# A change to a kernel

A Trainium2 kernel in raw Bass. Each change is traced through the code before it is run; then its result is given, and at the end why.

## The inputs

From the reference program:

~~~python
D_MODEL = 1024
BATCH = 1
SEQ = 256
DEPTH = 2
N_MIXERS = 4
ALPHA = (2 * DEPTH) ** 0.25
BETA = (8 * DEPTH) ** -0.25
LN_EPS = 1e-5
ML_HEADS = 4
ML_DV = D_MODEL // ML_HEADS
ML_DK = ML_DV // 2
ML_CHUNK = 64
ML_IN = 2 * ML_HEADS * ML_DK + 2 * D_MODEL + 4 * ML_HEADS
GLA_HEADS = 4
GLA_DK = D_MODEL // 2 // GLA_HEADS
GLA_DV = D_MODEL // GLA_HEADS
GLA_RANK = 16
GLA_TAU = 16.0
GLA_CHUNK = 32
GLA_IN = 2 * GLA_HEADS * GLA_DK + 2 * D_MODEL + 2 * GLA_RANK
LRU_WIDTH = D_MODEL
LRU_BLOCKS = 4
LRU_BW = LRU_WIDTH // LRU_BLOCKS
CONV_WIDTH = 4
LRU_C = 8.0
LRU_IN = 2 * LRU_WIDTH
MLA_HEADS = 8
MLA_NOPE = 128
MLA_ROPE = 64
MLA_DV = 128
MLA_Q_RANK = 384
MLA_KV_RANK = 256
MLA_IN = MLA_Q_RANK + MLA_KV_RANK + MLA_ROPE
ROPE_THETA = 10000.0
Q_BLOCK = 128
N_EXPERTS = 16
EXPERT_FF = 1024
CAPACITY_FACTOR = 2
N_MLSTM = (DEPTH - 0 + N_MIXERS - 1) // N_MIXERS
N_GLA = (DEPTH - 1 + N_MIXERS - 1) // N_MIXERS
N_LRU = (DEPTH - 2 + N_MIXERS - 1) // N_MIXERS
HEAD_DIM = 64
def setup_inputs(seed=0):
    out = dict(first_inputs(seed))
    for name, value in second_inputs(seed + 1).items():
        if name != "x":
            out[name + "_2"] = value
    for name, value in third_inputs(seed + 2).items():
        if name != "x":
            out[name + "_3"] = value
    return out
def setup_inputs(seed=0):
    import zlib
    import numpy as np
    out = dict(_drawn_inputs(seed))
    spreads = {}
    factors = {'mlstm_norm_g': 3.41,
     'gla_norm_g': 3.893,
     'l0_norm_g_2': 4.005,
     'l0_nsa_gate_b_2': 5.298,
     'l0_cmp_pe_k_2': 8.0,
     'mem_norm_g_2': 8.0,
     'pool_scale_3': 2.822,
     'c_w_in_3': 5.794,
     'c_w_out_3': 5.714,
     'rel_bias_3': 8.0,
     'final_norm_3': 2.789}
    for name, (base, spread) in spreads.items():
        noise = np.random.default_rng([zlib.crc32(name.encode()), seed]).standard_normal(out[name].shape)
        drawn = base * np.exp(spread * noise) if base else spread * noise
        out[name] = jnp.asarray(drawn.astype(out[name].dtype))
    for name, factor in factors.items():
        out[name] = (out[name] * factor).astype(out[name].dtype)
    return out
~~~

## The kernel

This version passes the check below. Parts that the changes do not touch are left out, as marked.

~~~python
import math
from contextlib import ExitStack, contextmanager
import numpy as np
import concourse.bass as bass
from concourse import mybir
F32 = mybir.dt.float32
F32R = mybir.dt.float32r
I32 = mybir.dt.int32
ALU = mybir.AluOpType
ACT = mybir.ActivationFunctionType
AX = mybir.AxisListType.X
P = 128
T = 256
TT = T // P
D = 1024
DC = D // P
BANK = 512
# ... lines 18 to 24 left out
NEG = -1e30
# ... lines 26 to 34 left out
E, CAP, FF = 16, 2 * T // 16, 1024
QUADS = E * CAP // P
EQ = P // CAP
HD = 64
# ... lines 39 to 71 left out
    own = np.where(p[None, :] <= p[:, None], 0.0, NEG)
# ... lines 73 to 122 left out
        self.small = self.place("small", [P, 768])
        self.small_i = self.place("small_integers", [P, 2], I32)
        self.keep = self.work[:, 4608:5120]
        self.ps = ctx.enter_context(nc.psum_tensor("accumulators", [P, 8, BANK], F32))
# ... lines 127 to 130 left out
        self.block = None
# ... lines 132 to 135 left out
        self.late = None
# ... lines 137 to 144 left out
        self.units, self.pieces = [], []
# ... lines 146 to 158 left out
        self.columns, self.column_start = {}, 488
# ... lines 160 to 165 left out
    def const(self, name, shape=None, rows=P):
        a, n = self.layout[name]
        v = self.cst[0:rows, a:a + n]
        return v
# ... lines 170 to 172 left out
        after = self.free_at[slot]
# ... lines 174 to 199 left out
        after = [free(k) for k in (slot, slot + 1)]
# ... lines 201 to 206 left out
        first, end = stream.ends(u)
# ... lines 208 to 296 left out
        entries, before = self.entries, self.stages - 1
# ... lines 298 to 330 left out
    def __init__(self, n, stream, unit, start, size, buffer, after):
        self.n, self.stream, self.unit, self.start, self.size, self.buffer, self.after = n, stream, unit, start, size, buffer, after
    def raw(self):
        return self.stream.slot(self.unit)[:, self.start:self.start + self.size]
    def high(self):
        return self.stream.m.highs_r[:, self.buffer, 0:self.size]
# ... lines 337 to 341 left out
    def __init__(self, m, units, sizes=(), pairs=0, extra=()):
        self.pairs, self.extra = pairs, extra
        self.m, self.parts, self.n, self.begin = m, units, len(units), m.use_count
        self.slots, self.full, self.end, self.pieces = [], [], [], []
        for u, parts in enumerate(units):
            if u in extra:
                slot, full, end, pieces = m.add_extra(self, u)
            elif u < pairs:
                slot, full, end, pieces = m.add_pair(self, u)
            else:
                slot, full, end, pieces = m.add_unit(self, u, parts, sizes[u] if sizes else ())
            self.slots.append(slot)
            self.full.append(full)
            self.end.append(end)
            self.pieces.append(pieces)
        m.queue.append(self)
# ... lines 358 to 365 left out
    def load(self, sp, u, part=None):
# ... lines 367 to 400 left out
class ColumnStream(Stream):
    def __init__(self, m, w, columns):
        units, sizes, self.first, self.per, self.step, self.widths = [], [], [], [], [], []
# ... lines 404 to 439 left out
    units = [[(lambda slot: slot.rearrange("p (c n) -> p c n", c=2), wv[:, c:c + 2, :])] for c in range(0, rows // P, 2)]
# ... lines 441 to 443 left out
    units = [[(lambda slot: slot, w[q, a, e])] for q in range(QUADS) for w in ws for a in range(DC // 4) for e in range(EQ)][:-EQ]
    rows = wd.rearrange("(q e) (p c) n -> q c e p n", e=EQ, p=P)[QUADS - 1]
# ... lines 446 to 452 left out
    units = [[(lambda slot: slot.rearrange("p (c n) -> p c n", c=DC), w[:, :, u * T:(u + 1) * T])] for u in range(D_FF // T) for w in ws]
# ... lines 454 to 457 left out
        last = pe.matmul(out, left[a], right[b], start=(start and i == 0), stop=(stop and i == 2), **kw)
    return last
def chain(eng, sem, start=0):
    done = [start]
    def link(ins):
        done[0] += 1
        ins.then_inc(sem, 1)
        eng.wait_ge(sem, done[0])
    return link
def bview(ap, axis, n):
    u = ap.unsqueeze(axis)
    shape = list(u.shape)
    shape[axis] = n
# ... lines 471 to 477 stand in the diff
        self.warm = m.small[:, 12:13]
        self.together = 4
    names = ("answered", "residual", "squares", "again", "mean_ready", "std_ready", "steps", "diagonal_ready", "turned", "scalar_moved", "vector_moved",
             "gain_loaded", "normed", "stored", "warmed")
    def half(self, t, h):
# ... lines 483 to 493 stand in the diff
                sp.wait_ge(s["normed"], t + 1)
                sp.dma_start(self.out[0, t * P:(t + 1) * P, :], self.m.x[:, t, :]).then_inc(s["stored"], 16)
            sp.wait_ge(s["stored"], 16 * TT)
    def tensor(self, pe, s):
        if self.gain is not None:
# ... lines 499 to 504 left out
    def residual(self, dve, s, acc, add, last, t, h):
# ... lines 506 to 510 left out
        dve.scalar_tensor_tensor(self.half(t, h), acc(t, h), by, self.half(t, h), ALU.mult, ALU.add).then_inc(s["residual"], 1)
    def warm_root(self, act, s):
        act.activation(self.warm, self.m.const("ones")[:, 0:1], ACT.Sqrt).then_inc(s["warmed"], 1)
    def scalar(self, act, s):
        gain = self.m.columns[self.gain] if self.gain is not None else None
        def square(t, h):
            act.wait_ge(s["residual"], 2 * t + h + 1)
            act.activation(self.spare(t, h), self.half(t, h), ACT.Square, scale=D ** -0.5, accum_out=self.sums[:, 0, t, h:h + 1]).then_inc(s["squares"], 1)
# ... lines 519 to 522 left out
        def high(t, c):
            act.wait_ge(s["turned"], (DC * t + c) // 2 + 1)
            act.activation(self.m.xT_r[:, c, 0, t * P:(t + 1) * P], self.turn(t, c), ACT.Copy, scale=gain[:, c:c + 1]).then_inc(s["scalar_moved"], 1)
# ... lines 526 to 551 left out
    def vector(self, dve, s, acc, add, last):
        gain = self.m.columns[self.gain] if self.gain is not None else None
        self.means = 0
        link = chain(dve, s["steps"])
        def residual(t, h):
            self.residual(dve, s, acc, add, last, t, h)
        def factor(r, t):
            if r == 0:
                dve.wait_ge(s["squares"], 2 * t + 2)
            else:
                dve.wait_ge(s["again"], 2 * t + 2)
            f = self.rstd[:, r, t:t + 1]
            dve.tensor_scalar(f, self.sums[:, r, t, 0:1], self.sums[:, r, t, 1:2], self.eps, ALU.add, ALU.add).then_inc(s["mean_ready"], 1)
            self.means += 1
            dve.wait_ge(s["std_ready"], self.means)
            link(dve.reciprocal(f, f))
            return f
        def diagonal(f, t):
            dve.tensor_scalar(self.diagonal[t], self.m.const("ident"), f, None, ALU.mult).then_inc(s["diagonal_ready"], 1)
        def normed(t):
# ... lines 572 to 578 stand in the diff
                                     self.m.xT_r[:, c, 0, t * P:(t + 1) * P].bitcast(F32), ALU.mult, ALU.subtract).then_inc(s["vector_moved"], 1)
        if self.gain is not None:
            self.m.xT_made = lambda pe, c: pe.wait_ge(s["vector_moved"], DC + c // self.together * self.together + self.together)
        residual(0, 0)
        residual(0, 1)
        if self.final is not None:
# ... lines 585 to 593 left out
        else:
            diagonal(factor(0, 0), 0)
            residual(1, 0)
            residual(1, 1)
# ... lines 598 to 600 left out
            diagonal(factor(0, 1), 1)
        for t in range(TT):
# ... lines 603 to 630 stand in the diff
        for t in range(TT):
            last = pe.matmul(m.ps[:, 6, t * P:(t + 1) * P], m.const("ones"), self.diagonal[t], start=True, stop=True)
        last.then_inc(spread, 1)
        pe.sem_inc(m.entered, 1)
        m.late = None
    def moved(self, dve, spread, spread_moved):
        dve.wait_ge(spread, 1)
# ... lines 638 to 709 stand in the diff
        link(dve.tensor_scalar(self.halved, self.factor, 0.5, None, ALU.mult))
# ... lines 711 to 718 left out
class LnTail:
    def __init__(self, m, layer, i, norm, into, scratch=None, eps=1e-5, gain=None):
        self.gain = gain
        self.m, self.norm, self.into, self.scratch, self.eps = m, norm, into, scratch, eps
        self.rows = m.norm_rows[i]
# ... lines 724 to 726 left out
        self.rstd, self.shift, self.warm = m.small[:, 28:30], m.small[:, 30:32], m.small[:, 32:33]
# ... lines 728 to 744 left out
    def half(self, t, h):
        return self.m.x[:, t, h * BANK:(h + 1) * BANK]
# ... lines 747 to 752 left out
    def both(self, c):
        return self.m.ps[:, 4 + c // 2, c % 2 * T:c % 2 * T + T]
# ... lines 755 to 770 stand in the diff
                pe.wait_ge(s["scalar_moved"], 2)
            else:
                pe.wait_ge(s["vector_moved"], 2)
# ... lines 774 to 784 left out
        ident = m.const("ident")
# ... lines 786 to 800 left out
    def scalar(self, act, s):
# ... lines 802 to 805 left out
        def normed(t, h):
            act.wait_ge(s["shift_ready"], t + 1)
            act.activation(self.half(t, h), self.place(t, h), ACT.Identity, scale=self.rstd[:, t:t + 1],
                           bias=self.shift[:, t:t + 1]).then_inc(s["scalar_normed"], 1)
# ... lines 810 to 839 left out
        self.link = link = chain(dve, s["router_steps"])
# ... lines 841 to 846 left out
        link, sums = self.link, self.m.ps[:, 4, 0:2 * E]
        dve.wait_ge(s["router_summed"], 1)
        link(dve.tensor_copy(self.offset, sums[:, E:2 * E]))
        dve.scalar_tensor_tensor(self.weights, bview(sums[:, 0:E], 1, DC), -1.0 / D, self.weights, ALU.mult, ALU.add).then_inc(s["router_centred"], 1)
# ... lines 851 to 867 left out
    def normed(self, dve, s, residual=None):
# ... lines 869 to 885 left out
        def factor(t):
# ... lines 887 to 901 left out
                dve.tensor_copy(m.xT[:, 2 * k:2 * k + 2, :], self.bank_of(k)).then_inc(s["vector_moved"], 1)
# ... lines 903 to 936 left out
class Out:
    def __init__(self, m, stream, chunks, lhs, tail, bank=0, hidden=None):
        self.m, self.stream, self.chunks, self.lhs, self.tail, self.bank, self.hidden = m, stream, chunks, lhs, tail, bank, hidden
        tail.bank = (bank + 4) % 8
# ... lines 941 to 946 left out
    def product(self, pe, i, t, h, last=False):
# ... lines 948 to 950 left out
    def chunk(self, pe, i, order=(0, 1), before=None):
        self.begin(pe, i)
        for t in order:
            if before:
                before(i, t)
# ... lines 956 to 962 stand in the diff
        for h in range(2):
            self.product(pe, a, 0, h)
        if ready:
            ready()
# ... lines 967 to 972 stand in the diff
            self.product(pe, b, 1, h, True).then_inc(m.used if h == 1 else answered, 1)
# ... lines 974 to 981 left out
    def vector(self, dve, s, add=1.0):
        self.m.lows(dve, self.stream.last_piece() + 1 + AHEAD)
        self.tail.vector(dve, s, self.place, add, lambda eng: self.stream.wait_used(eng, self.stream.n - 1))
class JoinedOut:
    def __init__(self, m, stream, chunks, lhs, tail):
        self.m, self.stream, self.chunks, self.tail = m, stream, chunks, tail
        self.names = ["out_" + n for n in tail.names]
        self.out = Out(m, stream, chunks, lhs, tail)
    def own(self, s):
        return {n: s["out_" + n] for n in self.tail.names}
    def sync(self, sp, s, rows_free):
        self.stream.fill(sp, 0)
        rows_free(sp)
        self.tail.sync(sp, self.own(s))
        self.stream.fill(sp, self.stream.n)
# ... lines 997 to 1003 stand in the diff
        self.tail.warm_root(act, self.own(s))
        self.tail.scalar(act, self.own(s))
    def vector(self, dve, s):
        self.m.lows(dve, self.stream.last_piece() + 1)
        self.tail.vector(dve, self.own(s), self.out.place, 1.0, lambda eng: self.stream.wait_used(eng, self.stream.n - 1))
# ... lines 1009 to 1041 left out
def mlstm(m, in_stream, out_stream, tail):
# ... lines 1043 to 1054 left out
    rows = w[0:H, 4096:4096 + 4 * T].rearrange("p (d k t) -> p d k t", d=2, k=2)
# ... lines 1056 to 1058 left out
    stats, mv, rstd = ([m.small[:, 64 + 18 * h + a:64 + 18 * h + a + n] for h in range(H)] for a, n in ((0, 12), (12, 4), (16, 2)))
    ident, ones = m.const("ident"), m.const("ones")
    masks = m.cst[:, m.layout["neg_fwd"][0]:m.layout["neg_fwd"][0] + 4 * T].rearrange("p (d n) -> p d n", d=2)[:, :, 0:P]
    assert m.layout["neg_causal"][0] == m.layout["neg_fwd"][0] + 2 * T
    gain = m.columns["mlstm_norm_g"]
# ... lines 1064 to 1066 left out
    spread = m.ps[:, 5, :].rearrange("p (d t) -> p d t", d=2)
# ... lines 1068 to 1072 left out
    def turned(h, c):
        return m.ps[:, 4 + h, c * T:c * T + T]
# ... lines 1075 to 1082 left out
    joined = JoinedOut(m, out_stream, DC, lambda c, t: [x[:, t * P:(t + 1) * P] for x in chunk(c)], tail)
# ... lines 1084 to 1309 left out
                dve.tensor_tensor(h_acc[h], h_acc[h], o[h // 2][:, :, h % 2 * ML_DV:(h % 2 + 1) * ML_DV], ALU.mult).then_inc(s["gated"], 1)
# ... lines 1311 to 1381 left out
def moe(m, stream, layer, routed, tail, after_rows, under=None):
# ... lines 1383 to 1400 left out
    ident, ones = m.const("ident"), m.const("ones")
# ... lines 1402 to 1407 left out
    sums = (2, 6)
# ... lines 1409 to 1416 left out
    tail.then = stream_after(m, stream)
# ... lines 1418 to 1448 left out
                row_steps(m, pool, s["rows_done"], m.norms, m.norm_rows[1])
# ... lines 1450 to 1705 left out
def gla(m, in_stream, out_stream, tail):
    LOW, Q, K, V, Z = 0, 1, 2, 3, 5
    H, DK, DV, R = 4, P, 2 * P, GLA_RANK
# ... lines 1709 to 1721 left out
    stats, mv, rstd = ([m.small[:, 64 + 18 * h + a:64 + 18 * h + a + n] for h in range(H)] for a, n in ((0, 12), (12, 4), (16, 2)))
    ident, ones = m.const("ident"), m.const("ones")
    gain, bias = m.columns["gla_norm_g"], m.columns["gla_gate_b"]
# ... lines 1725 to 1731 left out
    def turned(h, c):
        return m.ps[:, 4 + h, c * T:c * T + T]
# ... lines 1734 to 1746 left out
    joined = JoinedOut(m, out_stream, DC, lambda c, t: [x[:, t * P:(t + 1) * P] for x in chunk(c)], tail)
    experts = stream_after(m, out_stream)
    tail.early = True
# ... lines 1750 to 1973 left out
                dve.tensor_tensor(h_acc[h], h_acc[h], z[h // 2][:, :, h % 2 * DV:(h % 2 + 1) * DV], ALU.mult).then_inc(s["gated"], 1)
# ... lines 1975 to 2030 left out
    def __init__(self, m, a, rows, tiles):
        self.m, self.a, self.rows, self.tiles = m, a, rows, tiles
        w = m.work
        self.bias = m.small[0:32, 56:56 + HEADS]
        self.line, self.bucket = w[0:HEADS, 3328:3840], w[0:32, 3840:4096]
        self.mem = m.arena[:, 5120:7168].rearrange("p (t n) -> p t n", t=TT)
        self.pieces = m.arena[:, 5120:7168].rearrange("p (k c n) -> p k c n", k=2, c=2)
        self.weights = [a[k].rearrange("(c p) n -> p c n", p=P) for k in ("l1_w_mem_kv_2", "l0_w_mem_kv_2")]
        self.late, self.early = w[:, 1024:2048], w[:, 5120:6144]
        self.kept = m.arena[:, 12288:13312]
        self.sin, self.cos, self.k, self.pos = (w[:, x:y] for x, y in ((0, 512), (512, 1024), (1024, 1536), (1536, 1792)))
        self.pos_i = m.place("positions", [P, T], I32, m.at["work"] + 4 * 2048)
        self.attn = [m.arena[:, 11520 + T * i:11520 + T * (i + 1)] for i in range(2)]
        self.ret = [m.keep[:, T * i:T * (i + 1)] for i in range(2)]
        self.ss = m.small[:, 54:56]
        self.gain = m.columns["mem_norm_g"]
    def half(self, c):
        return self.m.ps[:, c % 4 // 2, c % 2 * T:c % 2 * T + T]
# ... lines 2049 to 2133 left out
    def normed(self, dve, s):
        dve.wait_ge(s["squares"], TT)
        dve.tensor_scalar(self.ss, self.ss, 1.0 / D, 1e-6, ALU.mult, ALU.add).then_inc(s["mean_ready"], 1)
        dve.wait_ge(s["root_ready"], 1)
        link = chain(dve, s["angle_steps"])
        link(dve.reciprocal(self.ss, self.ss))
        for t in range(TT):
            dve.tensor_scalar(self.mem[:, t, :], self.mem[:, t, :], self.ss[:, t:t + 1], None, ALU.mult).then_inc(s["scaled"], 1)
# ... lines 2142 to 2152 left out
        link = chain(dve, s["angle_steps"], 1)
# ... lines 2154 to 2160 left out
        for part in (TURN, TURN_LOW, TURN_LAST):
# ... lines 2162 to 2172 left out
    def __init__(self, m, stream, kinds, places, cos=None, sin=None, tmp=None, half=(), late=None):
        self.m, self.stream, self.kinds, self.places, self.late = m, stream, kinds, places, late
        self.cos, self.sin, self.tmp, self.half = cos, sin, tmp, half
        self.scalar_count = [sum((k in self.SCALAR) + (k in ("half_silu", "late_row_silu")) for k in kinds[:u + 1]) for u in range(len(kinds))]
        self.vector_count = [sum(k in self.VECTOR for k in kinds[:u + 1]) for u in range(len(kinds))]
        self.swap_count = [sum(k == "swapped" for k in kinds[:u + 1]) for u in range(len(kinds))]
        self.rotated_count = [sum(k in ("swapped", "paired") for k in kinds[:u + 1]) for u in range(len(kinds))]
# ... lines 2180 to 2202 left out
            def turned(i):
                return three(pe, self.block(u, i), [y[:, i * P:(i + 1) * P] for y in w], x, first and i % 2 == 0, last_one, skip_group_check=True)
# ... lines 2205 to 2266 left out
        rows = slice(0, HD) if (u, h) in self.half else slice(None)
        zz, turned, t = z[rows, 2 * h:2 * h + 2, :], banks[rows, h, :].rearrange("p (i t) -> p i t", i=2), self.tmp[rows, 0:2, :]
# ... lines 2269 to 2318 left out
    def __init__(self, m, diagonal, rows_of, eps=1e-6):
        self.m, self.rows_of, self.eps = m, rows_of, eps
        self.diagonal = [diagonal[:, t * P:(t + 1) * P] for t in range(TT)]
        self.factor, self.sums = m.small[:, 300:302], m.small[:, 302:306].rearrange("p (t h) -> p t h", t=TT)
# ... lines 2323 to 2348 left out
    def __init__(self, q, k, v, rows, gate, high, low, causal=True, out=((6, 384), (7, 384)), own=None, compressed=None):
        self.q, self.k, self.v, self.rows, self.gate, self.high, self.low = q, k, v, rows, gate, high, low
        self.causal, self.out, self.own, self.compressed = causal, out, own, compressed
# ... lines 2352 to 2362 left out
    def __init__(self, m, units, L, PT, compressed_scores=None, compressed_turned=None, scale=HD ** -0.5):
        self.m, self.units, self.L, self.PT, self.scale = m, units, L, PT, scale
        self.flat, self.ct = compressed_scores, compressed_turned
        self.cs = [x.rearrange("p (t s) -> p t s", t=TT)[:, :, 0:NCMP] for x in compressed_scores or ()]
        self.least = [m.small[:, 24 * p:24 * p + 6] for p in range(2)]
        self.sums = [m.small[:, 24 * p + 6:24 * p + 12] for p in range(2)]
        self.exps, self.limited, self.weighed = [0], [0], [0]
        for u in units:
            self.exps.append(self.exps[-1] + (6 if u.compressed else 4))
            self.limited.append(self.limited[-1] + (5 if u.compressed else 4 if u.causal else 1))
            self.weighed.append(self.weighed[-1] + (5 if u.compressed else 4))
# ... lines 2374 to 2506 left out
    def high(self, act, s, i):
        u = self.units[i]
        rows = self.out_rows(u)
        act.wait_ge(s["gated"], i + 1)
        act.copy(u.high[rows], u.gate[rows]).then_inc(s["high"], 1)
# ... lines 2512 to 2530 left out
def even_layer(m, in_stream, out_stream, a, kvm, cos, sin, tiles_stored):
# ... lines 2532 to 2552 left out
    def half(x, b):
        return x[b * HD:(b + 1) * HD]
# ... lines 2555 to 2577 left out
    def of_chunk(c):
        return 2 * c + 2 if c < 4 else c + 5
    with m.stage("even", *proj.names, *heads.names, *tail.names, *late.names, "pe_turned", "pe_moved", "products_summed", "hidden", "constant_ready", "hidden_ready", "made", "keys_ready",
# ... lines 2581 to 2592 left out
        def _(pe):
# ... lines 2594 to 2663 left out
            heads.score(pe, s, apart)
            chunk(7)
# ... lines 2666 to 2672 stand in the diff
            def between(u, k):
                if (u, k) == (0, 3):
                    late.scalar(act, s, s["flat_zeroed"])
# ... lines 2676 to 2793 left out
def memory_pair(kvm, z, halves, c, out):
    both = [slice(0, HD), slice(HD, P)]
    return Pair([z[rows, c, :] for rows in both], [kvm[rows, c, :] for rows in both],
                lambda b, k: kvm[:, 2 + k, (2 * c + b) * HD:(2 * c + b + 1) * HD], both, z[:, 2 + c, :], halves[:, c, :], halves[:, 2 + c, :], causal=False, out=out)
def odd_layer(m, in_stream, out_stream, a, kvm, cos, sin):
    H = RET_HEADS
# ... lines 2800 to 2805 left out
    late = m.late
# ... lines 2807 to 2816 left out
    rstd, shift = m.small[:, 76:78], m.small[:, 78:80]
# ... lines 2818 to 2821 left out
    ident = m.const("ident")
# ... lines 2823 to 2829 stand in the diff
        own = {n: s["out_" + n] for n in tail.names}
# ... lines 2831 to 2840 left out
        def _(pe):
# ... lines 2842 to 2897 left out
            def answered(i, t):
# ... lines 2899 to 2902 left out
            for i in range(len(chunks) - 2):
                product.chunk(pe, i, (1, 0) if i == 0 else (0, 1), answered)
# ... lines 2905 to 2911 stand in the diff
            def normed(h):
                act.wait_ge(s["var_ready"], h + 1)
                act.activation(rstd, rstd, ACT.Sqrt).then_inc(s["std_ready"], 1)
                act.wait_ge(s["shift_ready"], h + 1)
                for t in range(TT):
                    act.activation(v[h][:, t, :], m.ps[:, 5 + t, :], ACT.Identity, scale=rstd[:, t:t + 1],
                                   bias=shift[:, t:t + 1]).then_inc(s["normed"], 1)
# ... lines 2919 to 3013 left out
def ffn(m, gu_stream, down_stream, tail):
# ... lines 3015 to 3019 left out
    late = m.late
    def half(k, u):
        return hT[:, k, 2 * u:2 * u + 2, :].rearrange("p c t -> p (c t)")
    def bank(u, part, f):
        return u % 2 * 4 + part * 2 + f
    def sides(u, part):
        acc = m.ps[:, bank(u, part, 0):bank(u, part, 0) + 2, :]
# ... lines 3027 to 3033 stand in the diff
            tail.sync(sp, s)
# ... lines 3035 to 3037 left out
        def _(pe):
            for u in range(n):
                for part in range(2):
                    pieces = gs.pieces[2 * u + part]
                    if u >= 2:
                        if part == 0:
                            pe.wait_ge(s["gate_summed"], u - 1)
# ... lines 3045 to 3048 left out
                    for c in range(DC):
# ... lines 3050 to 3055 left out
                        for f in range(2):
                            high, low = (x[:, f * P:(f + 1) * P] for x in w)
                            acc = m.ps[:, bank(u, part, f), :]
                            pe.matmul(acc, high, m.xT_r[:, c, :, :].rearrange("p k t -> p (k t)"), start=(c == 0), stop=False, skip_group_check=True)
# ... lines 3060 to 3066 stand in the diff
            out.hidden = hidden
# ... lines 3068 to 3074 stand in the diff
            def rounded(u):
                act.wait_ge(s["hidden"], u + 1)
                act.copy(half(0, u), prod[:, u % 2, :]).then_inc(s["hidden_high"], 1)
            for u in range(n):
                m.highs(act, gs.piece(4 * u + 2 + LEAD))
# ... lines 3080 to 3085 stand in the diff
                act.wait_ge(s["scaled"], u + 1)
                act.activation(gate[:, u % 2, :], gate[:, u % 2, :], ACT.Silu).then_inc(s["silu_out"], 1)
# ... lines 3088 to 3091 left out
                if u >= 2:
                    act.wait_ge(s["hidden_low"], u - 1)
                act.copy(two(prod, u), sides(u, 1)[0]).then_inc(s["up_copied"], 1)
# ... lines 3095 to 3098 left out
        def _(dve):
# ... lines 3100 to 3102 left out
            for u in range(n):
# ... lines 3104 to 3106 left out
                dve.wait_ge(s["gate_copied"], u + 1)
                dve.tensor_tensor(two(gate, u), sides(u, 0)[1], two(gate, u), ALU.add).then_inc(s["gate_summed"], 1)
                dve.wait_ge(s["gate_summed"], u + 1)
                dve.tensor_tensor(two(gate, u), two(gate, u), bview(late.rows_of, 1, 2), ALU.mult).then_inc(s["scaled"], 1)
                m.lows(dve, gs.piece(4 * u + 4 + LEAD) - 1)
                dve.wait_ge(s["up_copied"], u + 1)
                dve.tensor_tensor(two(prod, u), sides(u, 1)[1], two(prod, u), ALU.add).then_inc(s["up_summed"], 1)
                dve.wait_ge(s["silu_out"], u + 1)
                dve.wait_ge(s["up_summed"], u + 1)
                dve.tensor_tensor(prod[:, u % 2, :], gate[:, u % 2, :], prod[:, u % 2, :], ALU.mult).then_inc(s["hidden"], 1)
# ... lines 3117 to 3122 stand in the diff
    GATE, VALUE, POOLED = 0, 1, 2
    PAD = CONV_K - 1
    OFF = 16
# ... lines 3126 to 3140 left out
    late = m.late
# ... lines 3142 to 3146 left out
    stats, mv, rstd = m.small[:, 80:92], m.small[:, 92:96], m.small[:, 96:98]
# ... lines 3148 to 3159 left out
    with m.stage("pool_conv", *proj.names, *("out_" + n for n in tail.names), "spread", "spread_moved", "pool_w_loaded", "conv_w_loaded", "cw_copied", "cw_spread",
# ... lines 3161 to 3163 left out
        own = {n: s["out_" + n] for n in tail.names}
# ... lines 3165 to 3197 left out
        def _(pe):
# ... lines 3199 to 3241 left out
            pe.wait_ge(s["normed"], 1)
            pe.wait_ge(s["pool_low"], C)
            for c in range(C):
                for t in range(TT):
                    last = pe.transpose(second(c)[:, t * P:(t + 1) * P], tn[:, t, c * P:(c + 1) * P], ident)
            last.then_inc(s["back_turned"], 1)
            chunk(3)
# ... lines 3249 to 3255 stand in the diff
            for u in range(3):
                for k in range(4):
# ... lines 3258 to 3282 left out
        def _(dve):
            link = chain(dve, s["steps"])
            def gated(half):
# ... lines 3286 to 3307 left out
            for g in range(C):
                sums = lv[g + 1][:, 0, OFF:]
# ... lines 3310 to 3344 left out
    def __init__(self, m, units, L, PT, bias, left_out, tiles):
        super().__init__(m, units, L, PT)
        self.bias, self.left_out, self.tiles = bias, left_out, tiles
# ... lines 3348 to 3370 left out
    def high(self, act, s, i):
        u = self.units[i]
        act.wait_ge(s["summed"], i + 1)
        act.copy(u.high.rearrange("p (t n) -> p t n", t=TT), self.sums_out(u)).then_inc(s["high"], 1)
# ... lines 3375 to 3380 left out
def selected_attention(m, in_stream, out_stream, tiles, tail):
# ... lines 3382 to 3410 left out
    with m.stage("selected", *proj.names, *heads.names, *("out_" + n for n in tail.names), "index_scores", "relu_out", "index_steps", "index_used", "index_spread", "keys_moved", "weights_moved", joined=True) as (block, s):
# ... lines 3412 to 3424 left out
        def _(pe):
# ... lines 3426 to 3477 left out
            def chunk(c):
                pe.wait_ge(s["gated"], c + 1)
                out.chunk(pe, c, (0, 1), banks_free)
            for i in range(early, len(units)):
# ... lines 3482 to 3485 left out
                heads.turn(pe, s, i)
                if i < len(units) - 1:
# ... lines 3488 to 3494 stand in the diff
            def relu(h):
                act.wait_ge(s["index_scores"], h + 1)
# ... lines 3497 to 3608 left out
def third_block(m, q, a, rows, tiles, out):
    scratch = m.work[:, 4096:4352]
# ... lines 3611 to 3621 left out
USED = ["x", "mlstm_w_in", "mlstm_gate_b", "mlstm_norm_g", "mlstm_w_out", "gla_w_in", "gla_gate_w", "gla_gate_b",
        "gla_norm_g", "gla_w_out", "moe_router", "moe_w_gate", "moe_w_up", "moe_w_down", "ln_g", "ln_b",
        "mem_2", "positions_2", "l0_norm_g_2", "l0_w_in_2", "l0_nsa_gate_b_2", "l0_cmp_pe_k_2", "l0_cmp_w1_k_2",
        "l0_cmp_w2_k_2", "l0_cmp_pe_v_2", "l0_cmp_w1_v_2", "l0_cmp_w2_v_2", "l0_w_mem_kv_2", "l0_w_out_2", "l1_norm_g_2",
        "l1_w_in_2", "l1_w_mem_kv_2", "l1_w_out_2", "mem_norm_g_2", "final_norm_g_2",
        "ffn1_norm_3", "ffn1_w_gate_3", "ffn1_w_up_3", "ffn1_w_down_3", "mix_norm_3", "ffn2_norm_3", "ffn2_w_gate_3",
        "ffn2_w_up_3", "ffn2_w_down_3", "ab_w_in_3", "pool_w_3", "pool_scale_3", "conv_w_3", "conv_b_3", "conv_ln_g_3",
        "conv_ln_b_3", "ab_w_out_3", "c_w_in_3", "c_w_out_3", "rel_bias_3", "final_norm_3"]
# ... lines 3630 to 3636 stand in the diff
def permuted_columns(a):
    return [(f"{k}p_{layer}", a[k][layer, 0]) for k in ("ln_g", "ln_b") for layer in range(DEPTH)]
def streams(m, a):
    ColumnStream(m, a["mlstm_w_in"][0], MLSTM_UNITS)
    rows_stream(m, a["mlstm_w_out"][0], D)
# ... lines 3642 to 3660 left out
def begin(m, x, gate_b):
    ident = m.const("ident")
    def pair(t, c):
        return m.ps[:, 4 * t + c // 2, 0:2 * P].rearrange("p (c n) -> p c n", c=2)
# ... lines 3665 to 3729 left out
def kernel(**inputs):
# ... lines 3731 to 3742 left out
    consts = nc.dram_tensor("constants_dram", table.shape, F32, kind="ExternalInput").ap()
    out = nc.dram_tensor("out_dram", (1, T, D), F32, kind="ExternalOutput").ap()
    rows = nc.dram_tensor("bias_rows", (HEADS, 2 * T), F32, kind="Internal").ap()
    tiles = nc.dram_tensor("bias_tiles", (HEADS, TT, P, T), F32, kind="Internal").ap()
# ... lines 3747 to 3749 left out
~~~

## The check

Each version is built for the chip and then run in the instruction-level simulator with its race detector on. The run must end, and the outputs must be finite and agree with the reference within bounds. A version can fail by a data race, a semaphore race, a deadlock, NaN or inf, wrong values, a read of memory that it has not written, or a refusal by the build. The simulator fills memory that was never written with NaN and refuses most reads of bytes that still belong to an earlier tile. The race detector takes semaphore waits and drains, with what follows from them, as order. Queue order serves between TensorE's matmuls and transposes, except in the row-tile case below; on another engine it does not order a compute instruction's write after an earlier compute instruction's read, whatever the distance. It also counts as data races, when nothing orders them, two engines on one PSUM bank and 32-partition quadrant, reads included; two matmuls from different row tiles of one tiling mode into one bank and quadrant; and two Pool instructions in which different Q7 cores both read or both write the same 16 partitions, the cores being counted from each operand's start partition. A wait on an engine's compute instruction covers its earlier compute instructions. Most reads of SBUF or PSUM bytes last written under another tensor's name are refused, padding included.

## Change 1, to the kernel above

~~~diff
--- before.py
+++ after.py
@@ -471,7 +471,7 @@
     return u.to_broadcast(shape)
 class RmsTail:
     def __init__(self, m, scratch, gain=None, final=None, rows=None, out=None, eps=1e-6):
-        self.m, self.gain, self.final, self.rows, self.out, self.eps = m, gain, final, rows, out, eps
+        self.m, self.gain, self.final, self.gain_rows, self.out, self.eps = m, gain, final, rows, out, eps
         self.diagonal = [scratch[:, t * P:(t + 1) * P] for t in range(TT)]
         self.sums = m.small[:, 0:8].rearrange("p (r t h) -> p r t h", r=2, t=TT)
         self.rstd = m.small[:, 8:12].rearrange("p (r t) -> p r t", r=2)
@@ -483,11 +483,13 @@
         return self.m.x[:, t, h * BANK:(h + 1) * BANK]
     def turn(self, t, c):
         return self.m.ps[:, (self.bank + 4 * t) % 8 + c // 2, c % 2 * P:c % 2 * P + P]
+    def first(self, pe, s):
+        pass
     def spare(self, t, h):
         return self.m.ps[:, (self.bank + 4) % 8 + 2 * t + h, :]
     def sync(self, sp, s):
         if self.final is not None:
-            sp.dma_start(self.rows, self.final.partition_broadcast(P)).then_inc(s["gain_loaded"], 16)
+            sp.dma_start(self.gain_rows, self.final.partition_broadcast(P)).then_inc(s["gain_loaded"], 16)
     def store(self, sp, s):
         if self.out is not None:
             for t in range(TT):
@@ -572,7 +574,7 @@
             f = factor(0, t)
             dve.wait_ge(s["gain_loaded"], 16)
             x = self.m.x[:, t, :]
-            dve.scalar_tensor_tensor(x, x, f, self.rows, ALU.mult, ALU.mult).then_inc(s["normed"], 1)
+            dve.scalar_tensor_tensor(x, x, f, self.gain_rows, ALU.mult, ALU.mult).then_inc(s["normed"], 1)
         def low(t, c):
             dve.wait_ge(s["scalar_moved"], (DC * t + c) // 2 * 2 + 2)
             dve.scalar_tensor_tensor(self.m.xT_r[:, c, 1, t * P:(t + 1) * P], self.turn(t, c), gain[:, c:c + 1],
@@ -603,28 +605,34 @@
             for c in range(ahead if t == 0 else 0, DC):
                 low(t, c)
 class LateTail(RmsTail):
-    def __init__(self, m, scratch, gain, final=None, rows=None, eps=1e-6, rows_of=None):
-        super().__init__(m, scratch, gain, final, rows, None, eps)
+    def __init__(self, m, scratch, gain, final=None, rows=None, eps=1e-6, rows_of=None, final_column=None):
+        super().__init__(m, scratch, gain, final, None, None, eps)
+        self.gain_rows, self.final_column, self.both_gains = rows, final_column, m.small[:, 13:13 + DC]
         self.factor, self.halved = m.small[:, 40:42], m.small[:, 42:44]
         self.rows_of = m.work[:, 2048:2304] if rows_of is None else rows_of
     def pair(self, c):
-        bank = ((4, 5, 6, 7) if self.bank == 4 else (4, 5, 2, 3))[c // 2]
-        return self.m.ps[:, bank, c % 2 * T:c % 2 * T + T]
+        bank = ((4, 5, 6, 7) if self.bank == 4 else (4, 5, 2, 3))[self.turn_of(c) % 4]
+        return self.m.ps[:, bank, (c + 1) % 2 * T:(c + 1) % 2 * T + T]
+    def turn_of(self, c):
+        return (c + 1) // 2
     def junk(self, t, h):
         return self.m.ps[:, h if t == 0 else (self.bank + 4) % 8 + 2 + h, :]
+    def turned_part(self, pe, t, c):
+        m = self.m
+        return pe.transpose(self.pair(c)[:, t * P:(t + 1) * P], m.x[:, t, c * P:(c + 1) * P], m.const("ident"))
+    def first(self, pe, s):
+        pe.wait_ge(s["residual"], 2)
+        for c in range(DC):
+            self.turned_part(pe, 0, c)
     def tensor(self, pe, s):
-        m = self.m
-        rows_done = s["residual"] if self.final is None else s["normed"]
-        for g in range(2):
-            for t in range(TT):
-                if t == 0:
-                    pe.wait_ge(rows_done, 2)
-                else:
-                    pe.wait_ge(rows_done, 3 + g)
-                for c in range(DC // 2 * g, DC // 2 * (g + 1)):
-                    last = pe.transpose(self.pair(c)[:, t * P:(t + 1) * P], m.x[:, t, c * P:(c + 1) * P], m.const("ident"))
-                    if t == 1 and c % 2 == 1:
-                        last.then_inc(s["turned"], 1)
+        for c in range(DC):
+            if c % (DC // 2) == 0:
+                pe.wait_ge(s["residual"], 3 + c // (DC // 2))
+            if c == DC - 1:
+                pe.wait_ge(s["vector_moved"], 1)
+            last = self.turned_part(pe, 1, c)
+            if c % 2 == 0 or c == DC - 1:
+                last.then_inc(s["turned"], 1)
     def spread(self, pe, spread):
         m = self.m
         pe.wait_ge(self.own["diagonal_ready"], TT)
@@ -638,72 +646,77 @@
         dve.tensor_copy(self.rows_of, self.m.ps[:, 6, 0:T]).then_inc(spread_moved, 1)
         dve.wait_ge(spread_moved, 1)
     def scalar(self, act, s):
-        gain = self.m.columns[self.gain]
-        again = s["squares"] if self.final is None else s["again"]
-        of = s["residual"] if self.final is None else s["normed"]
-        last_sums = 0 if self.final is None else 1
+        gain = self.m.columns[self.gain] if self.final is None else self.both_gains
         def square(r, t, h, done, counted):
             act.wait_ge(done, 2 * t + h + 1)
             act.activation(self.junk(t, h), self.half(t, h), ACT.Square, scale=D ** -0.5, accum_out=self.sums[:, r, t, h:h + 1]).then_inc(counted, 1)
         def high(c):
-            act.wait_ge(s["turned"], c // 2 + 1)
+            if self.final is not None and c == 0:
+                act.wait_ge(s["stored"], 1)
+            act.wait_ge(s["turned"], self.turn_of(c) + 1)
             act.activation(self.m.xT_r[:, c, 0, :], self.pair(c), ACT.Copy, scale=gain[:, c:c + 1]).then_inc(s["scalar_moved"], 1)
+        square(0, 0, 0, s["residual"], s["squares"])
+        square(0, 0, 1, s["residual"], s["squares"])
+        for c in range(3):
+            high(c)
+        square(0, 1, 0, s["residual"], s["squares"])
+        high(3)
+        high(4)
+        square(0, 1, 1, s["residual"], s["squares"])
+        for c in range(5, DC):
+            high(c)
         if self.final is not None:
             for t in range(TT):
                 for h in range(2):
-                    square(0, t, h, s["residual"], s["squares"])
-                act.wait_ge(s["mean_ready"], t + 1)
-                f = self.rstd[:, 0, t:t + 1]
-                act.activation(f, f, ACT.Sqrt).then_inc(s["std_ready"], 1)
-                if t == 0:
-                    square(1, 0, 0, of, again)
-                    square(1, 0, 1, of, again)
-        else:
-            square(0, 0, 0, of, again)
-            square(0, 0, 1, of, again)
-        high(0)
-        high(1)
-        square(last_sums, 1, 0, of, again)
-        high(2)
-        high(3)
-        square(last_sums, 1, 1, of, again)
-        for c in range(4, DC):
-            high(c)
-        act.wait_ge(s["mean_ready"], 1 if self.final is None else TT + 1)
+                    square(1, t, h, s["normed"], s["again"])
+            act.wait_ge(s["mean_ready"], 1)
+            act.activation(self.rstd[:, 0], self.rstd[:, 0], ACT.Sqrt).then_inc(s["std_ready"], 1)
+        act.wait_ge(s["mean_ready"], 1 if self.final is None else 2)
         act.activation(self.factor, self.factor, ACT.Sqrt).then_inc(s["std_ready"], 1)
+    def normed_rows(self, act, done):
+        if self.final is not None:
+            for t in range(TT):
+                act.activation(self.m.x[:, t, :], self.m.x[:, t, :], ACT.Copy, scale=self.rstd[:, 0, t:t + 1]).then_inc(done, 1)
     def vector(self, dve, s, acc, add, last):
-        gain = self.m.columns[self.gain]
+        gain = self.m.columns[self.gain] if self.final is None else self.both_gains
         link = chain(dve, s["steps"])
         self.own = s
         def low(c):
-            dve.wait_ge(s["scalar_moved"], c // 2 * 2 + 2)
+            dve.wait_ge(s["scalar_moved"], c + 2 if c % 2 == 1 and c < DC - 1 else c + 1)
             dve.scalar_tensor_tensor(self.m.xT_r[:, c, 1, :], self.pair(c), gain[:, c:c + 1],
                                      self.m.xT_r[:, c, 0, :].bitcast(F32), ALU.mult, ALU.subtract).then_inc(s["vector_moved"], 1)
-        def normed(t):
-            dve.wait_ge(s["squares"], 2 * t + 2)
-            f = self.rstd[:, 0, t:t + 1]
-            dve.tensor_scalar(f, self.sums[:, 0, t, 0:1], self.sums[:, 0, t, 1:2], self.eps, ALU.add, ALU.add).then_inc(s["mean_ready"], 1)
-            dve.wait_ge(s["std_ready"], t + 1)
-            link(dve.reciprocal(f, f))
-            dve.wait_ge(s["gain_loaded"], 16)
-            for h in range(2):
-                x = self.half(t, h)
-                dve.scalar_tensor_tensor(x, x, f, self.rows[:, h * BANK:(h + 1) * BANK], ALU.mult, ALU.mult).then_inc(s["normed"], 1)
         self.m.xT_made = lambda pe, c: pe.wait_ge(s["vector_moved"], c + 1)
         self.m.late = self
+        if self.final is not None:
+            dve.tensor_tensor(self.both_gains, self.m.columns[self.final_column], self.m.columns[self.gain], ALU.mult).then_inc(s["stored"], 1)
+            dve.wait_ge(s["stored"], 1)
         for t in range(TT):
             for h in range(2):
                 self.residual(dve, s, acc, add, last, t, h)
-            if self.final is not None:
-                normed(t)
         for c in range(6):
             low(c)
-        sums = self.sums[:, 0 if self.final is None else 1]
-        dve.wait_ge(s["squares"] if self.final is None else s["again"], 2 * TT)
-        dve.scalar_tensor_tensor(self.factor, sums[:, :, 0], self.eps, sums[:, :, 1], ALU.add, ALU.add).then_inc(s["mean_ready"], 1)
+        sums = self.sums
+        if self.final is None:
+            dve.wait_ge(s["squares"], 2 * TT)
+            dve.scalar_tensor_tensor(self.factor, sums[:, 0, :, 0], self.eps, sums[:, 0, :, 1], ALU.add, ALU.add).then_inc(s["mean_ready"], 1)
         low(6)
         low(7)
-        dve.wait_ge(s["std_ready"], 1 if self.final is None else TT + 1)
+        if self.final is not None:
+            f = self.rstd[:, 0]
+            dve.wait_ge(s["gain_loaded"], 16)
+            dve.wait_ge(s["squares"], 2 * TT)
+            for t in range(TT):
+                for h in range(2):
+                    x = self.half(t, h)
+                    dve.tensor_tensor(x, x, self.gain_rows[:, h * BANK:(h + 1) * BANK], ALU.mult).then_inc(s["normed"], 1)
+            link(dve.scalar_tensor_tensor(f, sums[:, 0, :, 0], self.eps, sums[:, 0, :, 1], ALU.add, ALU.add))
+            dve.wait_ge(s["again"], 2 * TT)
+            link(dve.scalar_tensor_tensor(self.factor, f, self.eps, sums[:, 1, :, 0], ALU.mult, ALU.add))
+            dve.sem_inc(s["mean_ready"], 1)
+            dve.tensor_tensor(self.factor, self.factor, sums[:, 1, :, 1], ALU.add).then_inc(s["mean_ready"], 1)
+            dve.wait_ge(s["std_ready"], 1)
+            link(dve.reciprocal(f, f))
+        dve.wait_ge(s["std_ready"], 1 if self.final is None else 2)
         link(dve.reciprocal(self.factor, self.factor))
         for t in range(TT):
             dve.tensor_scalar(self.diagonal[t], self.m.const("ident"), self.factor[:, t:t + 1], None, ALU.mult).then_inc(s["diagonal_ready"], 1)
@@ -755,16 +768,20 @@
     def router_sums(self, pe, s):
         pe.wait_ge(s["router_reduced"], 2)
         pe.matmul(self.m.ps[:, 4, 0:2 * E], self.m.const("ones"), self.reduced, start=True, stop=True).then_inc(s["router_summed"], 1)
+    def turned_part(self, pe, s, t, h):
+        pe.wait_ge(s["residual"], 2 * t + h + 1)
+        for c in range(4 * h, 4 * h + 4):
+            last = pe.transpose(self.both(c)[:, t * P:(t + 1) * P], self.m.x[:, t, c * P:(c + 1) * P], self.m.const("ident"))
+            if c % 2 == 1 and t == 1:
+                last.then_inc(s["turned"], 1)
+    def first(self, pe, s):
+        pe.wait_ge(s["router_centred"], 1)
+        for h in range(2):
+            self.turned_part(pe, s, 0, h)
     def route(self, pe, s):
         m = self.m
-        pe.wait_ge(s["router_centred"], 1)
-        for t in range(TT):
-            for h in range(2):
-                pe.wait_ge(s["residual"], 2 * t + h + 1)
-                for c in range(4 * h, 4 * h + 4):
-                    last = pe.transpose(self.both(c)[:, t * P:(t + 1) * P], m.x[:, t, c * P:(c + 1) * P], m.const("ident"))
-                    if c % 2 == 1 and t == 1:
-                        last.then_inc(s["turned"], 1)
+        for h in range(2):
+            self.turned_part(pe, s, 1, h)
         m.busy(pe, 0, 2)
         for r in range(2):
             if r == 0:
@@ -956,7 +973,7 @@
             for h in range(2):
                 last = self.product(pe, i, t, h)
         last.then_inc(self.m.used, 1)
-    def finish(self, pe, answered, ready=None):
+    def finish(self, pe, answered, ready=None, turned=None):
         m, a, b = self.m, self.chunks - 2, self.chunks - 1
         self.begin(pe, a)
         self.begin(pe, b)
@@ -967,6 +984,8 @@
         for h in range(2):
             self.product(pe, b, 0, h, True).then_inc(answered, 1)
         for h in range(2):
+            if h == 1 and turned:
+                turned()
             last = self.product(pe, a, 1, h)
             if h == 1:
                 last.then_inc(m.used, 1)
@@ -997,7 +1016,7 @@
     def tensor(self, pe, s, before, ready):
         for i in range(self.chunks - 2):
             self.out.chunk(pe, i, (1, 0) if i == 0 else (0, 1), before)
-        self.out.finish(pe, s["out_answered"], ready)
+        self.out.finish(pe, s["out_answered"], ready, lambda: self.tail.first(pe, self.own(s)))
         self.tail.tensor(pe, self.own(s))
     def scalar(self, act, s):
         self.m.highs(act, self.stream.last_piece() + 1)
@@ -2666,7 +2685,7 @@
             heads.turn(pe, s, apart)
             pe.wait_ge(s["low"], of_chunk(8))
             heads.answer(pe, s, apart)
-            out.finish(pe, s["answered"], lambda: pe.wait_ge(s["low"], of_chunk(9)))
+            out.finish(pe, s["answered"], lambda: pe.wait_ge(s["low"], of_chunk(9)), lambda: tail.first(pe, s))
             tail.tensor(pe, s)
         @block.scalar
         def _(act):
@@ -2823,7 +2842,7 @@
     units = [memory_pair(kvm, places[EQ_EZ], blocks(EQ_EZ, m.arena_r), c, ((4, 0), (4, P))) for c in range(2)]
     heads = Heads(m, units, [w[:, 2432:3456].rearrange("p (b n) -> p b n", b=2)] * 2, w[:, 3456:4480].rearrange("p (b n) -> p b n", b=2))
     chunks = [(high[h][:, c, :], low[h][:, c, :]) for h in range(H) for c in range(4)] + [(u.high, u.low) for u in units]
-    tail = LateTail(m, w[:, 0:256], "ffn1_norm_0", a["final_norm_g_2"], w[:, 5120:6144])
+    tail = LateTail(m, w[:, 0:256], "ffn1_norm_0", a["final_norm_g_2"], w[:, 5120:6144], final_column="final_norm_2")
     product = Out(m, out_stream, len(chunks), lambda c, t: [x[:, t * P:(t + 1) * P] for x in chunks[c]], tail)
     with m.stage("odd", *proj.names, *heads.names, *("out_" + n for n in tail.names), "decay_loaded", "ret_scores", "decayed", "out_ready", "var_ready", "std_ready", "shift_ready",
                  "normed", "gated_rows", "turned", "high_moved", "low_moved", "spread", "spread_moved", joined=True) as (block, s):
@@ -2905,7 +2924,7 @@
                 if i in (3, 5):
                     turn(3, i // 2 - 1)
             pe.wait_ge(s["low"], 2)
-            product.finish(pe, own["answered"])
+            product.finish(pe, own["answered"], None, lambda: tail.first(pe, own))
             tail.tensor(pe, own)
         @block.scalar
         def _(act):
@@ -3027,7 +3046,7 @@
         return acc[:, :, 0:T], acc[:, :, T:2 * T]
     def two(x, u):
         return x[:, u % 2, :].rearrange("p (f t) -> p f t", f=2)
-    with m.stage("ffn", "silu_out", "gate_copied", "gate_summed", "up_copied", "up_summed", "hidden", "hidden_high", "hidden_low", "scaled", "spread", "spread_moved", *tail.names, joined=True) as (block, s):
+    with m.stage("ffn", "silu_out", "gate_copied", "gate_summed", "up_copied", "up_summed", "hidden", "hidden_high", "hidden_low", "scaled", "spread", "spread_moved", "rows_normed", *tail.names, joined=True) as (block, s):
         @block.sync
         def _(sp):
             gs.fill(sp, gs.n)
@@ -3060,7 +3079,7 @@
                             last = pe.matmul(acc[:, 0:T], low, m.xT_r[:, c, 0, :], start=False, stop=(c == DC - 1), skip_group_check=True)
                         if c % 4 == 3:
                             last.then_inc(m.used, 1)
-                    if u == 0 and part == 0:
+                    if u == 0 and part == (0 if late.final is None else 1):
                         late.spread(pe, s["spread"])
             def hidden(pe, u):
                 pe.wait_ge(s["hidden_low"], u + 1)
@@ -3068,7 +3087,7 @@
             pe.wait_ge(s["up_summed"], n - 1)
             for i in range(FFC - 2):
                 out.chunk(pe, i)
-            out.finish(pe, s["answered"])
+            out.finish(pe, s["answered"], None, lambda: tail.first(pe, s))
             tail.tensor(pe, s)
         @block.scalar
         def _(act):
@@ -3080,6 +3099,7 @@
                 gs.wait_used(act, 2 * u)
                 if u == 0:
                     act.wait_ge(s["spread"], 1)
+                    late.normed_rows(act, s["rows_normed"])
                 if u >= 2:
                     act.wait_ge(s["hidden"], u - 1)
                 act.copy(two(gate, u), sides(u, 0)[0]).then_inc(s["gate_copied"], 1)
@@ -3117,6 +3137,8 @@
                 if u > 0:
                     rest(u - 1)
             rest(n - 1)
+            if late.final is not None:
+                dve.wait_ge(s["rows_normed"], TT)
             out.vector(dve, s, late.halved)
 def pool_conv(m, in_stream, out_stream, a, tail):
     C, B, S, J = 4, 4, 4, 8
@@ -3249,7 +3271,7 @@
             chunk(4)
             chunk(5)
             pe.wait_ge(s["conv_low"], C - 1)
-            out.finish(pe, own["answered"], lambda: pe.wait_ge(s["conv_low"], C))
+            out.finish(pe, own["answered"], lambda: pe.wait_ge(s["conv_low"], C), lambda: tail.first(pe, own))
             tail.tensor(pe, own)
         @block.scalar
         def _(act):
@@ -3488,7 +3510,7 @@
                     chunk(2 * (i - early) + 1)
                 heads.answer(pe, s, i)
             pe.wait_ge(s["gated"], len(units) - 1)
-            out.finish(pe, own["answered"], lambda: pe.wait_ge(s["gated"], len(units)))
+            out.finish(pe, own["answered"], lambda: pe.wait_ge(s["gated"], len(units)), lambda: tail.first(pe, own))
             tail.tensor(pe, own)
         @block.scalar
         def _(act):
@@ -3630,7 +3652,7 @@
 def columns(a):
     out = [("mlstm_norm_g", a["mlstm_norm_g"][0]), ("gla_gate_b", a["gla_gate_b"][0].rearrange("d n -> (d n)")),
            ("gla_norm_g", a["gla_norm_g"][0]), ("mem_norm_g", a["mem_norm_g_2"]), ("l0_norm_g", a["l0_norm_g_2"]),
-           ("l1_norm_g", a["l1_norm_g_2"])]
+           ("l1_norm_g", a["l1_norm_g_2"]), ("final_norm_2", a["final_norm_g_2"])]
     out += [(f"{k}_{layer}", a[f"{k}_3"][layer]) for k in ("ffn1_norm", "mix_norm", "ffn2_norm") for layer in range(DEPTH)]
     out += [(k, a[f"{k}_3"][0]) for k in ("pool_scale", "conv_b", "conv_ln_g", "conv_ln_b")]
     return out + [(f"{k}_{layer}{i}", a[k][layer, i]) for k in ("ln_g", "ln_b") for layer in range(DEPTH) for i in range(2)]
~~~

### Trace

1. Hunks in order.
- RmsTail: `rows` becomes `gain_rows`; `first` does nothing.
- LateTail: `both_gains` at small 13:21, new `pair`/`turn_of`, and `first` for the t=0 transposes. `tensor` keeps t=1. `scalar` and `vector` are reordered, and the final branch squares a second time after the highs.
- LnTail: `first` takes router_centred and the t=0 transposes; `route` keeps t=1.
- Out.finish: a `turned` callback before product(a,1,1).
- Callers (JoinedOut, even, odd, ffn, pool_conv, selected) pass `first`.
- odd: `final_column`.
- ffn: semaphore rows_normed, `late.normed_rows`, and the spread moved to part 1 when final.
- columns: one more gain column.

2. Is `both_gains` legal and written before use? Sums use small 0:8, rstd 8:12, warm 12; Heads uses 0:12 and 24:36. Columns 13:21 are disjoint from these. DVE writes them with `.then_inc(s["stored"], 1)` and waits for 1; ACT's high(0) waits `s["stored"], 1`. LateTail passes out=None, so no store DMA shares that semaphore. The writer precedes both readers.

3. Does the extra column fit? Columns start at 488 of 768. By the printed lists there are at most about 29 columns of eight, 232, ending near 720. No shortage shows.

4. Does the new pairing keep banks apart? With bank 4, pair puts c=0 in bank 4 upper half, 1 and 2 in bank 5, 3 and 4 in bank 6, 5 and 6 in bank 7, and 7 in bank 4 lower half. PE increments turned at c=0,2,4,6,7, giving 1 to 5. high(c) waits 1,2,2,3,3,4,4,5, which agrees. low(0) waits scalar_moved 1, low(1) and low(2) wait 3, low(5) and low(6) wait 7, low(7) waits 8. DVE therefore never reads a bank beside ACT. PE's c=7 of t=1 re-enters bank 4 only after `pe.wait_ge(s["vector_moved"], 1)`, which covers low(0) and through it high(0). The PSUM page warns that a bank and quadrant shared by two engines collides; here the waits separate them.

5. Can `first` block finish? It waits residual 2 after answered has been raised for (0,0), (0,1) and (1,0). DVE's residual(0,h) should need only the t=0 answers, but lines 506-510 and the body of `m.lows` are left out. Whether lows for the AHEAD pieces need the use of units a and b is not printed. For LnTail, the caller of `router_sums` is left out too. These remain unsettled and nothing is rested on them.

6. Do transposes inside finish harm open sums? With tail.bank 4 the accumulators are banks 0-3 and the transposes go to 4-7. With tail.bank 0 the accumulators are 4-7, t=0 sits in 4 and 5, already read by residual 2, and transposes use 4,5,2,3, while t=1 sums are in 6 and 7. The bits cleared lie in other banks than the open t=1 sums.

7. Does the in-place gain multiply race with readers of x? Before `dve.tensor_tensor(x, x, self.gain_rows...)`, low(7) has waited scalar_moved 8, hence turned 5 and all transposes. `dve.wait_ge(s["squares"], 2 * TT)` covers ACT's first squares. Both reader sets are ordered before the write.

8. The numbers of the final branch: normed reaches 4, and square(1,t,h) waits 2t+h+1, 1 to 4. again reaches 4. mean_ready becomes 1 by `dve.sem_inc` after a linked step, then 2 by the add. ACT takes square roots at 1 and 2, std_ready 1 and 2 match. factor is eps*(ms+eps)+ms2, which is the right denominator for the combined norms. Values agree here.

9. Where do the second squares write? `square(1, t, h, s["normed"], s["again"])` writes `self.junk(t, h)`. In odd, `Out(m, out_stream, ...)` has bank=0, so tail.bank is 4. junk(0,h) is bank h, 0 and 1; junk(1,h) is (4+4)%8+2+h, 2 and 3. These are ACT writes to banks 0-3, now issued after high(7).

10. Who else is in banks 0-3 then? The next stage is ffn, and LateTail hands it `self.m.xT_made = lambda pe, c: pe.wait_ge(s["vector_moved"], c + 1)`. The stages are `joined=True`, and `late.spread` is called by PE inside ffn's unit loop, so PE runs ffn's first matmuls while the tail still works. For u=0, part 0, `bank(u, part, f)` is 0*4+0+f, banks 0 and 1; part 1 is banks 2 and 3. For u<2 the printed `gate_summed` gate is skipped.

11. Is there an order between the two? In the old code square(1,0,h) came before high(0), so xT_made for c=0 (vector_moved 1, hence scalar_moved 2) covered the writes to banks 0 and 1; square(1,1,1) preceded high(4), so part 1's banks were covered by vector_moved 8. In the new code vector_moved 1 means only low(0), after high(0). Even vector_moved 8 precedes DVE's first gain multiply, which raises normed 1, which ACT awaits before square(1,0,0). So no xT_made wait covers any of the four second squares.

12. Could ffn's weights hold PE back? ACT's later `m.highs` calls follow tail.scalar in its program order, which would delay PE on those pieces. But `Out.vector` prepares lows through `last_piece() + 1 + AHEAD` before the tail, so the first gate pieces are made ahead. The matching ACT lines and AHEAD's value are left out; the form says PE may start c=0 with prepared pieces. In the other direction, ACT's square waits only normed, and no DVE step in this branch waits on an ffn matmul. The early matmul into bank 0 and ACT's square into bank 0 thus have no order either way.

13. What would follow in data? PE starts bank 0 at c=0 with the gate product; ACT then overwrites all 512 columns with squares, and later matmuls would add onto those. The Trainium skill's PSUM page says ACT writes do not alter the written bits, so accumulation continues over the junk. Wrong gates could result, but the race detector reports the unordered pair before any comparison.

14. Remaining places. `late.spread` to bank 6 waits diagonal_ready, which follows the last low. `normed_rows` reads x and rstd after `act.wait_ge(s["spread"], 1)`, hence after the reciprocal and all squares; DVE waits rows_normed 2 before the ffn residual. These are ordered.

15. Weighing: the second squares into banks 0-3 against ffn's u=0 matmuls is the clear fault, met in the odd-to-ffn handover. A deadlock through unseen lows or router lines is possible but not shown. The forecast is a data race on PSUM banks 0 and 1.

Verdict before the run: it fails with a data race (chance of passing: 13 in 100).

### Result

The version failed with a data race.

~~~text
PsumBankConflict: PSUM bank conflict (core 0): Activation WRITE(accumulators) and the earlier PE WRITE(accumulators) both use PSUM bank 0, partitions 0-31, and nothing orders them: the earlier instruction is PE instruction #5592 and engine Activation is only synchronized with PE instructions through #5562.
Prior Instruction I-11064 :  PE Matmult out=[dt.float32@accumulators_set:[[4096, 128], [1, 256]]] in=[dt.float32r@xT_halves_57_set+3584:[[4096, 128], [1, 256]], dt.float32r@weight_lows_50_set+16128:[[18432, 128], [1, 128]]] start_tensor_calc=False stop_tensor_calc=True tile_size=(128, 128) tile_position=(0, 0) 
Current Instruction I-10509 : ACT Activation wait:S[set0_30]>=1 out=[dt.float32@accumulators_set:[[4096, 128], [1, 512]], dt.float32@small_61_set+4:[[768, 128], [1, 1]]] in=[dt.float32@x_59_set:[[2048, 128], [1, 512]], 0, 0.03125, 0] func=ActivationFunctionType.Square  update:S[set0_21]++1
~~~

## Trying a fix

Steps 9 to 11 found this. `small_61_set+4` is `sums[:, 1, 0, 0:1]`, so the Activation write is `square(1, 0, 0)`, released by normed 1. PE #5592 is ffn's low matmul with c=7 in bank 0; ACT is synchronized only through #5562.

~~~diff
--- before.py
+++ after.py
@@ -650,5 +650,6 @@
         def square(r, t, h, done, counted):
             act.wait_ge(done, 2 * t + h + 1)
-            act.activation(self.junk(t, h), self.half(t, h), ACT.Square, scale=D ** -0.5, accum_out=self.sums[:, r, t, h:h + 1]).then_inc(counted, 1)
+            place = self.junk(t, h) if r == 0 else self.m.ps[:, 4 + 2 * t + h, :]
+            act.activation(place, self.half(t, h), ACT.Square, scale=D ** -0.5, accum_out=self.sums[:, r, t, h:h + 1]).then_inc(counted, 1)
         def high(c):
             if self.final is not None and c == 0:
~~~

The second squares move to banks 4 to 7. normed follows low(7), which follows every transpose and every high, so earlier users are finished. PE next enters those banks in `late.spread`, after diagonal_ready and thus after again, and with u=1 later still. No count or space changes. The remaining risk is a deadlock: the spread now follows part 1, and the lows that part 1 needs may rest on left-out lines. Chance of passing: 77 in 100.

The patched version passed the check.

The run confirms that banks 4 to 7 are free for the second squares and that the spread after part 1 does not deadlock in the simulator; the patched version was not run on a chip. The patch cures the fault by place: it adds no wait and gives up no overlap and no part of the change. The literal 4 suits a next stage that starts in banks 0-3, as ffn does. The printed code shows no other place to mend.

## Why change 1 failed

The rule is in the message and in the Trainium skill's PSUM page: two engines on one bank and quadrant need an order. Before the change, ACT's program order put each second square ahead of a high whose low releases ffn's matmuls into the same bank. The page measures a hardware error and mostly dropped ScalarE writes where two such accesses overlap in time; a square that does land over ffn's sums could make results on a chip wrong (not run).

The trace in hindsight. The forecast was right, and steps 9 to 11 decided it. Step 12 rested on left-out lines about prepared weight pieces; the message settles that, since PE had issued up to c=7 of u=0, part 0. Step 13's mid-sum picture was one schedule. In the reported pair the matmul is the c=7 low product, the last into columns 0-255 of bank 0, so later adding there does not occur. Step 5's doubt about a deadlock in `first` is settled for the simulator by the patched version, which keeps those callbacks. Step 3's column fit was an estimate, and that build also passed. The trace named no second fault, and the run showed none.

To carry over. When a scratch PSUM write is moved later in a tail whose next stage is joined, recheck, bank by bank, that some wait still orders the write against the next stage's matmuls there, or give the write banks that the next stage enters only behind such a wait.
